# A change to a kernel

A Trainium2 kernel in raw Bass. Each change is traced through the code before it is run; then its result is given, and at the end why.

## The inputs

From the reference program:

~~~python
D_MODEL = 1024
BATCH = 1
SEQ = 512
DEPTH = 2
N_META = 16
D_FF = 4 * D_MODEL
GDN_HEADS = 4
GDN_DK = 128
GDN_DV = 128
GDN_CONV = 4
GDN_CHUNK = 64
SB_HEADS = 8
SB_DH = 64
SB_BLOCK = 128
HG_HEADS = 8
HG_DK = D_MODEL // HG_HEADS
HG_DV = D_MODEL // HG_HEADS
HG_CHUNK = 64
N_EVEN = (DEPTH + 1) // 2
N_ODD = DEPTH // 2
DN_ALPHA = float((2 * DEPTH) ** 0.25)
DN_BETA = float((8 * DEPTH) ** -0.25)
LN_EPS = 1e-5
RMS_EPS = 1e-6
L2_EPS = 1e-6
GDN_QK_W = GDN_HEADS * GDN_DK
GDN_V_W = GDN_HEADS * GDN_DV
SB_W = SB_HEADS * SB_DH
AB_SPLITS = (GDN_QK_W, GDN_QK_W, GDN_V_W, GDN_V_W, GDN_HEADS, GDN_HEADS, SB_W, SB_W, SB_W)
AB_IN = sum(AB_SPLITS)
AB_OUT_IN = GDN_V_W + SB_W
HG_K_W = HG_HEADS * HG_DK
HG_V_W = HG_HEADS * HG_DV
C_SPLITS = (HG_K_W, HG_K_W, HG_V_W, HG_V_W)
C_IN = sum(C_SPLITS)
kernel_name = "hybrid_gdn_stickbreak_hgrn2_deepnorm"
_drawn_inputs = setup_inputs
def setup_inputs(seed: int = 0) -> dict:
    key = jax.random.key(seed)
    ks = jax.random.split(key, 18)
    nrm = lambda k, shape, scale: jax.random.normal(k, shape, jnp.float32) * scale
    x = nrm(ks[0], (BATCH, SEQ, D_MODEL), 1.0)
    meta_tokens = nrm(ks[1], (N_META, D_MODEL), 1.0)
    ab_w_in = nrm(ks[2], (N_EVEN, D_MODEL, AB_IN), D_MODEL ** -0.5)
    ab_conv_w = nrm(ks[3], (N_EVEN, GDN_CONV, 2 * GDN_QK_W + GDN_V_W), GDN_CONV ** -0.5)
    ab_a_log = jnp.log(jax.random.uniform(ks[4], (N_EVEN, GDN_HEADS), jnp.float32, 1.0, 16.0))
    dt = jnp.exp(jax.random.uniform(ks[5], (N_EVEN, GDN_HEADS), jnp.float32, math.log(1e-3), math.log(1e-1)))
    ab_dt_bias = dt + jnp.log(-jnp.expm1(-dt))
    ab_gnorm_g = 1.0 + nrm(ks[6], (N_EVEN, GDN_DV), 0.02)
    ab_w_out = nrm(ks[7], (N_EVEN, AB_OUT_IN, D_MODEL), (AB_OUT_IN ** -0.5) * DN_BETA)
    c_w_in = nrm(ks[8], (N_ODD, D_MODEL, C_IN), D_MODEL ** -0.5)
    c_lb_raw = nrm(ks[9], (DEPTH, HG_K_W), 0.1)
    c_gnorm_g = 1.0 + nrm(ks[10], (N_ODD, HG_DV), 0.02)
    c_w_out = nrm(ks[11], (N_ODD, HG_V_W, D_MODEL), (HG_V_W ** -0.5) * DN_BETA)
    ln_mix_g = 1.0 + nrm(ks[12], (DEPTH, D_MODEL), 0.02)
    ln_mix_b = nrm(ks[13], (DEPTH, D_MODEL), 0.02)
    mlp_w1 = nrm(ks[14], (DEPTH, D_MODEL, D_FF), D_MODEL ** -0.5)
    mlp_w2 = nrm(ks[15], (DEPTH, D_FF, D_MODEL), (D_FF ** -0.5) * DN_BETA)
    ln_ffn_g = 1.0 + nrm(ks[16], (DEPTH, D_MODEL), 0.02)
    ln_ffn_b = nrm(ks[17], (DEPTH, D_MODEL), 0.02)
    return {"x": x, "meta_tokens": meta_tokens, "ab_w_in": ab_w_in, "ab_conv_w": ab_conv_w,
            "ab_a_log": ab_a_log, "ab_dt_bias": ab_dt_bias, "ab_gnorm_g": ab_gnorm_g, "ab_w_out": ab_w_out,
            "c_w_in": c_w_in, "c_lb_raw": c_lb_raw, "c_gnorm_g": c_gnorm_g, "c_w_out": c_w_out,
            "ln_mix_g": ln_mix_g, "ln_mix_b": ln_mix_b, "mlp_w1": mlp_w1, "mlp_w2": mlp_w2,
            "ln_ffn_g": ln_ffn_g, "ln_ffn_b": ln_ffn_b}
def setup_inputs(seed=0):
    import zlib
    import numpy as np
    out = dict(_drawn_inputs(seed))
    spreads = {}
    factors = {'meta_tokens': 3.397,
     'ab_a_log': 3.828,
     'ab_gnorm_g': 23.311,
     'c_lb_raw': 8.0,
     'c_gnorm_g': 22.654}
    for name, (base, spread) in spreads.items():
        noise = np.random.default_rng([zlib.crc32(name.encode()), seed]).standard_normal(out[name].shape)
        drawn = base * np.exp(spread * noise) if base else spread * noise
        out[name] = jnp.asarray(drawn.astype(out[name].dtype))
    for name, factor in factors.items():
        out[name] = (out[name] * factor).astype(out[name].dtype)
    return out
~~~

## The kernel

This version passes the check below. Parts that the changes do not touch are left out, as marked.

~~~python
from contextlib import ExitStack
import concourse.bass as bass
from concourse import mybir
ALU = mybir.AluOpType
ACT = mybir.ActivationFunctionType
F32 = mybir.dt.float32
F32R = mybir.dt.float32r
BF16 = mybir.dt.bfloat16
P = 128
D = 1024
KT = D // P
SEQ, N_META = 512, 16
T = SEQ + N_META
HALF = T // 2
N_FULL = T // P
TAIL = T - N_FULL * P
DEPTH = 2
GH = 4
SH, SD = 8, 64
HH = 8
COLS = 256
ALPHA = float((2 * DEPTH) ** 0.25)
LN_EPS, RMS_EPS, L2_EPS = 1e-5, 1e-6, 1e-6
EXP_LN = "natural_log_exp_and_others"
LEVELS = [1, 2, 4, 8, 16, 32, 64]
NEG = -1e30
C_GE, C_SUFFIX, C_NEG, C_LEVEL = 0, P, 2 * P, 3 * P
C_SEL = C_LEVEL + len(LEVELS) * P
C_ALL = C_SEL + GH * P
P_LNG, P_LNB = 0, 4 * KT
P_CONV = 8 * KT
P_LB = P_CONV + 12 * 4
P_GN = P_LB + 2 * HH
P_ALL = P_GN + 2
ZW = 1376
Z_PARTS = [(0, 0, 512, 0), (1, 128, 400, 512), (0, 512, 16, 912), (4, 512, 16, 928),
           (2, 256, 272, 944), (3, 384, 160, 1216)]
Z_BANKS = [(0, 0, 512), (1, 512, 432), (2, 944, 432)]
QPAD = T + 16
KH = T - P
FILLED = 3
STEPS = 2 * KT
N_CONST_LOADS = 6
PHASES = [("qkv", 6), ("z0", 2), ("qk", 4), ("v0", 2), ("out0", 4), ("mlp0", 32),
          ("f", 4), ("v1", 4), ("q1", 4), ("z1", 4), ("out1", 4), ("mlp1", 32)]
N_STAGES = sum(n for _, n in PHASES)
def _counts():
    at, stages, feature, evacs = {}, 0, 0, 1
    for name, n in PHASES:
        at[name] = (stages, feature, evacs)
        stages += n
        if name not in ("v0", "v1"):
            feature += n
            evacs += n // 2 + n // 4 if name.startswith("mlp") else n
    at["end"] = (stages, feature, evacs)
    return at
AT = _counts()
def z_where(col):
    for bank, first, n in Z_BANKS:
        if first <= col < first + n:
            return bank, col - first
def z_runs(tile, q0, q1):
    return [(c + max(s, q0) - s, max(s, q0), min(s + n, q1) - max(s, q0))
            for j, s, n, c in Z_PARTS if j == tile and max(s, q0) < min(s + n, q1)]
class Signal:
    def __init__(self, sem, per=1, step=1):
        self.sem, self.per, self.step = sem, per, step
    def at(self, i, k=None):
        k = self.per - 1 if k is None else k
        return i * (self.per * self.step) + (k + 1) * self.step
class HeadSignal:
    def __init__(self, both, a, together):
        self.sem, self.both, self.a, self.together = both.sem, both, a, together
    def at(self, i, k=None):
        per = self.both.per // 2
        k = per - 1 if k is None else k
        return self.both.at(i, self.a * per + k if self.together else 2 * k + self.a)
class HeadBuffers:
    FIRST, SECOND = 3 * T + 5 * SEQ, 5 * SEQ + P + 4
    def __init__(self, first, second):
        self.b, self.k, self.e = (first[:, x * T:(x + 1) * T] for x in range(3))
        rest = first[:, 3 * T:self.FIRST]
        self.ee, self.kt = (rest[:, x * 2 * SEQ:(x + 1) * 2 * SEQ].rearrange("p (s t) -> p s t", s=2) for x in range(2))
        self.qt = rest[:, 4 * SEQ:5 * SEQ].rearrange("p (s t) -> p s t", s=2)
        self.scores, kh_turned, states, self.kh = (second[:, x * SEQ:(x + 1) * SEQ] for x in range(4))
        self.kh_turned, self.states = (x.rearrange("p (c t) -> p c t", c=4) for x in (kh_turned, states))
        self.v = second[:, 4 * SEQ:5 * SEQ + P].rearrange("p (c t) -> p c t", c=5)
        self.decay = second[:, 5 * SEQ + P:5 * SEQ + P + 3]
def hybrid_trunk(nc, h_in, wstream, wgate, consts, hmasks, params, gate_params, out):
    ctx = ExitStack()
    with ctx:
        def levels(n):
            return [(x, x + 1) for x, m in enumerate(LEVELS[1:]) if 2 * m <= n]
        def sb(name, shape, dt=F32, c=ctx):
            return c.enter_context(nc.sbuf_tensor(name, shape, dt))
        def sig(name, per=1, step=1):
            return Signal(ctx.enter_context(nc.semaphore(name)), per, step)
        def head_sigs(name, per=1, together=False):
            both = sig(name, 2 * per)
            return [HeadSignal(both, a, together) for a in range(2)]
        PS = ctx.enter_context(nc.psum_tensor("banks", [P, 8, 512], F32))
# ... lines 102 to 110 left out
        ident = sb("ident", [P, P])
# ... lines 112 to 116 left out
        ones = sb("ones", [P, P])
        ones_d = sb("ones_d", [P, P])
        ones_h = sb("ones_h", [P, P])
        small = sb("small", [P, 4])
        eps_ln, eps_rms = small[:, 0:1], small[:, 1:2]
        gp = sb("gp", [GH, 3])
        lbt = sb("lbt", [P, 8, HH])
        lb, one_minus_lb = lbt[:, 0, :], lbt[:, 1, :]
        m0 = ExitStack()
        qkv = sb("qkv", [P, 12, T], c=m0)
        zqk = sb("zqk", [P, 3 * GH, T], c=m0)
        z0, qk = zqk[:, 0:GH, :], zqk[:, GH:3 * GH, :]
        con = sb("con", [P, C_ALL], c=m0)
        mask_in = qkv[:, 0:5, :].rearrange("p c (a t) -> p (c a) t", a=2)
        ge_mask = con[:, C_GE:C_GE + P]
        suffix = con[:, C_SUFFIX:C_SUFFIX + P]
        def level_mask(n, l):
            return con[0:n, C_LEVEL + l * P:C_LEVEL + l * P + n]
        def heads(ap, n):
            return ap.rearrange("p (o n) -> p o n", o=1).broadcast_to((n, GH, n))
        def sel_of(a):
            return con[0:GH, C_SEL + a * P:C_SEL + (a + 1) * P]
        ga = ExitStack()
        wg = sb("wg", [P, KT, 36], c=ga)
        beta = sb("beta", [GH, T], c=ga)
        gcum = sb("gcum", [GH, T], c=ga)
        colg = sb("colg", [P, N_FULL + 1, 2, GH], c=ga)
        cv = ExitStack()
        conv_in = sb("conv_in", [P, 2, T + 3], c=cv)
        conv_acc = sb("conv_acc", [P, 2, T], c=cv)
        nrm_a = sb("nrm_a", [P, 2, 2, T], c=cv)
        gtmp = sb("gtmp", [GH, 3, T], c=cv)
        cv.close()
        lp = ExitStack()
        kS, qS, vS, GB, BB, DM, MT, TT, TM, XS, AT0, KD, VB, EG, SS = (
            sb(n, [P, GH, P], c=lp) for n in ("kS", "qS", "vS", "GB", "BB", "DM", "MT", "TT", "TM", "XS", "AT0",
                                              "KD", "VB", "EG", "SS"))
        RR, VN = GB, MT
        ML = sb("ML", [P, 2, GH, P], c=lp)
        gsm = sb("gsm", [P, 6, GH], c=lp)
        gcol, bcol, gdiff, kd4, eg4, nb4 = (gsm[:, x, :] for x in range(6))
        gsel = sb("gsel", [GH, 2, P], c=lp)
        lp.close()
        ga.close()
        at = ExitStack()
        vt = sb("vt", [P, 5, SH * SD], c=at)
        sq_k = sb("sq_k", [P, 640], c=at)
        sq_q = sb("sq_q", [P, QPAD], c=at)
        sq_v = sb("sq_v", [P, 5, P], c=at)
        zs = sb("zs", [P, 2, ZW], c=at)
        sp = sb("sp", [P, 2, ZW], c=at)
        at.close()
        nb = ExitStack()
        nrm_b = sb("nrm_b", [P, 2, 2, T], c=nb)
        nb.close()
        m0.close()
        ln = ExitStack()
        rstd = sb("rstd", [P, T], c=ln)
        lnsq = sb("lnsq", [P, 2, T], c=ln)
        ln.close()
        ml = ExitStack()
        hid_hi = sb("hid_hi", [P, 16, T], F32R, c=ml)
        hid_lo = sb("hid_lo", [P, 16, T], F32R, c=ml)
        relu = sb("relu", [P, 2, T], c=ml)
# ... lines 181 to 249 left out
        r_made = sig("r_made")
        a_made = sig("a_made")
        vnew_done = sig("vnew_done")
        vnew_copied = sig("vnew_copied")
        qd_made = sig("qd_made")
        kd_made = sig("kd_made")
        o_done = sig("o_done")
        kv_done = sig("kv_done")
        o_copied = sig("o_copied")
        pair_staged = sig("pair_staged")
        z_done = sig("z_done", 2)
        softplus_made = sig("softplus_made", 2)
        z_copied = sig("z_copied", 2)
        suffix_done = sig("suffix_done", 2)
        weights_made = sig("weights_made", 2)
        values_staged = sig("values_staged")
        values_done = sig("values_done", 2)
        pair_free = sig("pair_free")
        gdn_lo_made = sig("gdn_lo_made", GH)
        level_taken = head_sigs("level_taken", 8)
        level_product = head_sigs("level_product", 7)
        diag_product = head_sigs("diag_product")
        kh_made = head_sigs("kh_made")
        kh_turned = head_sigs("kh_turned")
        kh_copied = head_sigs("kh_copied")
# ... lines 275 to 329 left out
        block = ctx.enter_context(nc.Block())
        def part(ap, m, which):
            return ap.rearrange("p (b s r) -> p b s r", s=2, r=m)[:, :, which, :]
        def halves(ap):
            return ap.rearrange("p (a t) -> p a t", a=2)
        def pair(m):
            return PS[:, 2 * m:2 * m + 2, 0:HALF]
        @block.sync
        def _(sp_):
            def load_stage(n, u):
                sp_.dma_start(w_raw[:, u, :], wstream[n]).then_inc(w_loaded[u].sem, 16)
# ... lines 341 to 353 left out
            def split_hi(n, u, first, round_):
                pool.wait_ge(w_loaded[u].sem, w_loaded[u].at(round_))
                if not first:
                    pool.wait_ge(stage_done.sem, n - 1)
                pool.sem_inc(pool_waited.sem, 1)
                pool.tensor_scalar(w_hi[:, u, :], w_raw[:, u, :], 1.0, 0.0, ALU.mult, ALU.add).then_inc(w_hi_made.sem, 1)
            def split_lo(n, u):
                pool.wait_ge(w_hi_made.sem, w_hi_made.at(n))
                pool.tensor_tensor(w_lo[:, u, :], w_raw[:, u, :], w_hi[:, u, :].bitcast(F32),
                                   ALU.subtract).then_inc(w_lo_made.sem, 1)
            def split(n, u, first, round_):
                split_hi(n, u, first, round_)
                split_lo(n, u)
            def split_rounds(a, b):
                with pool.Fori(a, b) as i:
                    for u in range(2):
                        split(i * 2 + u, u, False, i)
# ... lines 371 to 373 left out
            def mask_level(i, n, l):
                pool.wait_ge(m_made.sem, m_made.at(i))
                if l > 1:
                    pool.wait_ge(x_done.sem, x_done.at(i, l - 2))
                pool.tensor_tensor(ML[0:n, l % 2, :, 0:n], MT[0:n, :, 0:n], heads(level_mask(n, l + 1), n),
                                   ALU.mult).then_inc(level_masked.sem, 1)
# ... lines 380 to 408 left out
        def _(pe):
# ... lines 410 to 426 left out
            def x_tile(k):
                return x_hi[:, k, :], x_lo[:, k, :]
            def project(name, rounds, fresh=None):
                n0, _, e0 = AT[name]
                if fresh is not None:
                    for u in range(2):
                        stage_fm(n0 + u, u, x_tile, e0 + u, fresh=fresh if u == 0 else None)
                with pe.Fori(0 if fresh is None else 1, rounds) as i:
                    for u in range(2):
                        stage_fm(i * 2 + (n0 + u), u, x_tile, i * 2 + (e0 + u))
# ... lines 437 to 461 left out
            def head_norm_sums(r, groups, sq, weight):
                for g in range(groups):
                    pe.wait_ge(norm_squared.sem, norm_squared.at(r + g))
                    if g > 1:
                        pe.wait_ge(norm_logged.sem, norm_logged.at(r + g - 2))
                    for a in range(2):
                        for j in range(2):
                            mm = pe.matmul(PS[:, 4 * (g % 2) + 2 * a + j, 0:HALF], weight[:, :],
                                           sq[:, g % 2, a, j * HALF:(j + 1) * HALF], start=True, stop=True)
                    mm.then_inc(norm_summed.sem, 1)
                pe.wait_ge(norm_logged.sem, norm_logged.at(r + groups - 1))
# ... lines 473 to 522 left out
            def gdn_chunk(i, n, last, filled):
                n0, _, e0 = AT["z0"]
                def fill(s0, s1):
                    if not filled:
                        return
                    for step in range(s0, s1):
# ... lines 529 to 540 left out
                        if k == KT - 1:
                            mm.then_inc(tile_done[m].sem, 1)
                def each(bank, lhs, rhs, width=P, rows=n, signal=None, start=True, stop=True):
                    for a in range(GH):
                        mm = pe.matmul(PS[0:rows, bank, a * P:a * P + width], lhs(a), rhs(a), start=start, stop=stop)
                    if signal is not None:
                        mm.then_inc(signal.sem, 1)
# ... lines 548 to 609 left out
            project_tokens("v0", v_tile_done0, v_evacuated0, 1, 0)
            def scores(i, a, first=False):
                if a == 0:
                    pe.wait_ge(pair_staged.sem, pair_staged.at(i))
                if not first:
                    pe.wait_ge(logits_made.sem, logits_made.at(i - 1, a))
                rows = slice(a * SD, (a + 1) * SD)
                for j, q0, cnt, col in Z_PARTS:
                    bank, c = z_where(col)
                    diag = q0 == j * P
                    mm = pe.matmul(PS[:, 3 * a + bank, c:c + cnt], sq_k[rows, j * P:(j + 1) * P],
                                   sq_q[rows, q0:q0 + cnt], start=True, stop=not diag)
                    if diag:
                        w = min(P, cnt)
                        mm = pe.matmul(PS[:, 3 * a + bank, c:c + w], ident_b[:, :], neg_b[:, 0:w],
                                       start=False, stop=True)
                mm.then_inc(z_done.sem, 1)
            def suffix_sums(i, a):
                pe.wait_ge(softplus_made.sem, softplus_made.at(i, a))
                for j, q0, cnt, col in Z_PARTS:
                    bank, c = z_where(col)
                    later = [(r, q, m) for jj in range(j + 1, 5) for r, q, m in z_runs(jj, q0, q0 + cnt)]
                    mm = pe.matmul(PS[:, 3 * a + bank, c:c + cnt], suffix[:, :], sp[:, a, col:col + cnt],
                                   start=True, stop=not later)
                    for x, (r, q, m) in enumerate(later):
                        mm = pe.matmul(PS[:, 3 * a + bank, c + q - q0:c + q - q0 + m], ones[:, :],
                                       sp[:, a, r:r + m], start=False, stop=x == len(later) - 1)
                mm.then_inc(suffix_done.sem, 1)
            def weighted_values(i, a):
                if a == 0:
                    pe.wait_ge(pair_free.sem, pair_free.at(i))
                    pe.wait_ge(values_staged.sem, values_staged.at(i))
                pe.wait_ge(weights_made.sem, weights_made.at(i, a))
                rows = slice(a * SD, (a + 1) * SD)
                for bank, qa, qb in ((6, 0, 512), (7, 512, T)):
                    runs = [(j, r, q, m) for j in range(5) for r, q, m in z_runs(j, qa, qb)]
                    for x, (j, r, q, m) in enumerate(runs):
                        mm = pe.matmul(PS[rows, bank, q - qa:q - qa + m], sq_v[:, j, rows], sp[:, a, r:r + m],
                                       start=x == 0, stop=x == len(runs) - 1)
                mm.then_inc(values_done.sem, 1)
            scores(0, 0, True)
            scores(0, 1, True)
            with pe.Fori(0, SH // 2 - 1) as i:
                suffix_sums(i, 0)
                suffix_sums(i, 1)
                for a in range(2):
                    scores(i + 1, a)
                    weighted_values(i, a)
            for a in range(2):
                suffix_sums(SH // 2 - 1, a)
            for a in range(2):
                weighted_values(SH // 2 - 1, a)
            pe.wait_ge(pair_free.sem, pair_free.at(SH // 2))
            head_norm_sums(4, 2, nrm_b, ones_h)
            pe.wait_ge(gdn_lo_made.sem, gdn_lo_made.at(0))
            project("out0", 2)
            layer_norm_sums(0, "mlp0")
            mlp("mlp0", 0, 1)
            layer_norm_sums(1, "f")
            project("f", 2, 2)
# ... lines 670 to 675 left out
                def chunk(c):
                    return slice(N_META + c * P, N_META + (c + 1) * P)
# ... lines 678 to 727 left out
        def _(act):
            def hold():
                act.sem_inc(act_waited.sem, 1)
            def from_tile(m, n, f, dst, func):
                act.wait_ge(tile_done[m].sem, (n if m else f) + 1)
                hold()
                act.activation(halves(dst), pair(m), func).then_inc(evac[m].sem, 1)
            def evacuate(name, rounds, dst, func):
                n0, f0, _ = AT[name]
                with act.Fori(0, rounds) as i:
                    for u in range(2):
                        for m in range(2):
                            from_tile(m, i * 2 + (n0 + u), i * 2 + (f0 + u), dst[:, i * 4 + (2 * u + m), :], func)
            def evacuate_tokens(name, v_done, v_evac, rounds, dst):
                n0 = AT[name][0]
                with act.Fori(0, rounds) as i:
                    for u in range(2):
                        for j in range(5):
# ... lines 746 to 751 left out
                            act.activation(dst[0:rows, j, bass.ds(i * (2 * COLS) + u * COLS, COLS)],
                                           PS[0:rows, j, 0:COLS],
                                           ACT.Copy).then_inc(v_evac.sem, 1)
            def head_norms(r, groups, src, buf):
                for g in range(groups + 1):
                    if g < groups:
# ... lines 758 to 761 left out
                    if g:
# ... lines 763 to 766 left out
                        act.wait_ge(norm_logged.sem, norm_logged.at(r + g - 1))
                        act.activation(buf[:, b, :, :], buf[:, b, :, :], ACT.Exp, scale=-0.5).then_inc(norm_scaled.sem, 1)
            def layer_norm(r):
                for k in range(KT):
# ... lines 771 to 776 left out
                act.wait_ge(ln_logged.sem, ln_logged.at(r))
                act.activation(rstd[:, :], rstd[:, :], ACT.Exp, scale=-0.5).then_inc(ln_rstd_made.sem, 1)
                for k in range(KT):
                    act.wait_ge(ln_scaled.sem, ln_scaled.at(r, k))
                    col = P_LNB + r * KT + k
                    dst, done = (x_hi, x_hi_made) if r < 3 else (h, out_ready)
                    act.activation(dst[:, k, :], h[:, k, :], ACT.Identity, bias=par[:, col:col + 1]).then_inc(done.sem, 1)
            def mlp(name, r):
                n0, f0, _ = AT[name]
                for hf in range(2):
                    with act.Fori(0, 4) as i:
                        for u in range(2):
                            for m in range(2):
                                t = i * 4 + (2 * u + m)
                                from_tile(m, i * 2 + (n0 + 16 * hf + u), i * 2 + (f0 + 16 * hf + u), relu[:, m, :], ACT.Relu)
                                act.wait_ge(hidden_squared.sem, hidden_squared.at(r * 2 + hf, t))
                                hold()
                                act.activation(hid_hi[:, t, :], sqr[:, m, :],
                                               ACT.Copy).then_inc(hidden_hi_made.sem, 1)
            for dst, src in ((con[:], consts[:, P:]), (ident[:], consts[:, 0:P]), (mask_in, hmasks),
                             (par[:], params), (gp[:, 0:2], gate_params)):
                act.dma_start(dst, src).then_inc(consts_loaded.sem, 16)
            act.wait_ge(wg_cleared.sem, wg_cleared.at(0))
            act.dma_start(wg[:, :, 0:GH], wgate[0]).then_inc(wgate_loaded.sem, 16)
            act.dma_start(wg[:, :, 32:32 + GH], wgate[1]).then_inc(wgate_loaded.sem, 16)
            act.wait_ge(consts_loaded.sem, consts_loaded.at(N_CONST_LOADS - 1))
            for k in range(KT):
                act.activation(x_hi[:, k, :], h[:, k, :], ACT.Copy).then_inc(x_hi_made.sem, 1)
            act.wait_ge(consts_made.sem, consts_made.at(0))
            n0, f0, _ = AT["qkv"]
            with act.Fori(0, 3) as i:
                for u in range(2):
# ... lines 809 to 815 left out
            act.preload_act_table_set(EXP_LN)
            act.activation(gp[:, 2:3], gp[:, 0:1], ACT.Exp).then_inc(rate_made.sem, 1)
            act.activation(lbt[:, 6, :], lbt[:, 3, :], ACT.Exp)
            act.activation(lbt[:, 7, :], lbt[:, 4, :], ACT.Exp).then_inc(lb_exp.sem, 1)
            act.wait_ge(decay_logit_made.sem, decay_logit_made.at(0))
            act.activation(gtmp[:, 1, :], gtmp[:, 0, :], ACT.Abs).then_inc(gate_soft.sem, 1)
            act.wait_ge(gate_soft.sem, gate_soft.at(0, 0))
            act.activation(gtmp[:, 1, :], gtmp[:, 1, :], ACT.Exp, scale=-1.0).then_inc(gate_soft.sem, 1)
            act.wait_ge(gate_soft.sem, gate_soft.at(0, 1))
            act.activation(gtmp[:, 1, :], gtmp[:, 1, :], ACT.Ln, bias=small[0:GH, 2:3]).then_inc(gate_soft.sem, 1)
# ... lines 826 to 833 left out
            def gdn_chunk(i, n, last, filled):
                n0, f0, _ = AT["z0"]
                def take_tile(half):
                    if filled:
                        u, m = half // 2, half % 2
                        from_tile(m, i * 2 + (n0 + u), i * 2 + (f0 + u), zqk[:, i * 4 + half, :], ACT.Copy)
# ... lines 840 to 846 left out
                rows = PS[:, 4, :].rearrange("p (h t) -> p h t", h=GH)[:, :, 0:n]
                act.activation(GB[:, :, 0:n], rows, ACT.Copy).then_inc(gb_made.sem, 1)
                act.wait_ge(state_ready.sem, state_ready.at(i))
                act.activation(EG[:, :, 0:n], rows, ACT.Exp).then_inc(eg_made.sem, 1)
                act.wait_ge(beta_rows_done.sem, beta_rows_done.at(i))
                rows = PS[:, 5, :].rearrange("p (h t) -> p h t", h=GH)[:, :, 0:n]
                act.activation(BB[:, :, 0:n], rows, ACT.Copy).then_inc(bb_made.sem, 1)
                act.wait_ge(gdiff_made.sem, gdiff_made.at(i))
                act.activation(kd4[0:n], gdiff[0:n], ACT.Exp, scale=-1.0)
                act.activation(eg4[0:n], gcol[0:n], ACT.Exp).then_inc(col_decay_made.sem, 1)
                act.wait_ge(dm_exponent.sem, dm_exponent.at(i))
                act.activation(DM[0:n, :, 0:n], DM[0:n, :, 0:n], ACT.Exp).then_inc(dm_exp.sem, 1)
                act.wait_ge(t_turned.sem, t_turned.at(i))
                bank = [PS[0:n, b, :].rearrange("p (h t) -> p h t", h=GH) for b in range(8)]
                act.activation(TM[0:n, :, 0:n], bank[6][:, :, 0:n], ACT.Copy).then_inc(t_first.sem, 1)
                for l, _ in levels(n):
                    act.wait_ge(x_done.sem, x_done.at(i, l))
                    act.activation(XS[0:n, :, 0:n], bank[7][:, :, 0:n], ACT.Copy).then_inc(x_copied.sem, 1)
                    if l % 2:
                        take_tile(l // 2)
                act.wait_ge(vnew_done.sem, vnew_done.at(i))
                act.activation(VN[0:n, :, :], bank[7], ACT.Copy).then_inc(vnew_copied.sem, 1)
                act.wait_ge(o_done.sem, o_done.at(i))
                o = PS[:, 4, :].rearrange("p (h t) -> p h t", h=GH)[:, :, 0:n]
# ... lines 871 to 874 left out
                gdn_chunk(i, P, False, True)
            gdn_chunk(FILLED, P, False, False)
            gdn_chunk(N_FULL, TAIL, True, False)
            act.activation(z0, z0, ACT.Silu)
            act.wait_ge(pads_cleared.sem, pads_cleared.at(0))
            evacuate_tokens("v0", v_tile_done0, v_evacuated0, 1, vt)
            act.preload_act_table_set(EXP_LN)
            def stage_pair(i):
                act.activation(sq_k[:, 0:T], qk[:, i + GH, :], ACT.Copy)
                act.activation(sq_q[:, 0:T], qk[:, i, :], ACT.Copy).then_inc(pair_staged.sem, 1)
            def stage_values(i):
                act.activation(sq_v[:, :, :], vt[:, :, bass.ds(i * P, P)], ACT.Copy).then_inc(values_staged.sem, 1)
            def softplus(i, a, first=False):
                act.wait_ge(z_copied.sem, z_copied.at(i, a))
                if not first:
                    act.wait_ge(values_done.sem, values_done.at(i - 1, a))
                act.activation(sp[:, a, :], zs[:, a, :], ACT.Abs).then_inc(z_abs.sem, 1)
                act.wait_ge(z_abs.sem, z_abs.at(i, a))
                act.activation(sp[:, a, :], sp[:, a, :], ACT.Exp, scale=-1.0).then_inc(z_exp.sem, 1)
                act.wait_ge(z_exp.sem, z_exp.at(i, a))
                act.activation(sp[:, a, :], sp[:, a, :], ACT.Ln, bias=small[:, 2:3]).then_inc(z_log.sem, 1)
            def weights(i, a):
                act.wait_ge(logits_made.sem, logits_made.at(i, a))
                act.activation(sp[:, a, :], zs[:, a, :], ACT.Exp).then_inc(weights_made.sem, 1)
            def pair_out(i):
                act.wait_ge(values_done.sem, values_done.at(i))
                hold()
                act.activation(x_hi[:, i + GH, 0:512], PS[:, 6, :], ACT.Copy)
                act.activation(x_hi[:, i + GH, 512:T], PS[:, 7, 0:TAIL], ACT.Copy).then_inc(pair_hi_made.sem, 1)
            stage_pair(0)
            stage_values(0)
            softplus(0, 0, True)
            softplus(0, 1, True)
            with act.Fori(0, SH // 2 - 1) as i:
                stage_pair(i + 1)
                weights(i, 0)
                weights(i, 1)
                softplus(i + 1, 0)
                softplus(i + 1, 1)
                pair_out(i)
                stage_values(i + 1)
            weights(SH // 2 - 1, 0)
            weights(SH // 2 - 1, 1)
            pair_out(SH // 2 - 1)
            def gate(g0, src, tiles, hi_made):
                for a in range(tiles):
                    act.wait_ge(norm_gated.sem, norm_gated.at(g0 + a // 2))
                    act.activation(x_hi[:, a, :], src[:, a, :], ACT.Copy).then_inc(hi_made.sem, 1)
            act.wait_ge(o_copied.sem, o_copied.at(N_FULL))
            head_norms(4, 2, qkv[:, 0:GH, :], nrm_b)
# ... lines 925 to 936 left out
            with act.Fori(0, HH // 2) as i:
# ... lines 938 to 944 left out
                for a, hb in enumerate(head_sets):
                    act.wait_ge(b_made[a].sem, b_made[a].at(i))
                    act.activation(hb.e, hb.b, ACT.Exp).then_inc(eb_made[a].sem, 1)
                for l in range(len(LEVELS)):
                    for a, hb in enumerate(head_sets):
                        act.wait_ge(level_exponent[a].sem, level_exponent[a].at(i, l))
                        act.activation(hb.ee[:, l % 2, :], hb.ee[:, l % 2, :], ACT.Exp).then_inc(level_exp[a].sem, 1)
                    if l == 0:
                        for a, hb in enumerate(head_sets):
                            act.wait_ge(kh_exponent[a].sem, kh_exponent[a].at(i))
                            act.activation(hb.kh[:, 0:KH], hb.kh[:, 0:KH], ACT.Exp, scale=-1.0).then_inc(kh_exp[a].sem, 1)
                    if l == 1:
                        for a, hb in enumerate(head_sets):
# ... lines 958 to 976 left out
        def _(dve):
            def hold():
                dve.sem_inc(dve_waited.sem, 1)
            def head_norms(r, groups, src, buf, scale):
                for g in range(groups):
                    x = src[:, 2 * g:2 * g + 2, :]
                    dve.wait_ge(norm_scaled.sem, norm_scaled.at(r + g))
                    dve.scalar_tensor_tensor(x, x, scale(g), buf[:, g % 2, :, :], ALU.mult,
                                             ALU.mult).then_inc(norm_applied.sem, 1)
            def gate(r, g0, groups, src, buf, z, gain, hi_made, lo_made):
                for g in range(groups + 1):
                    if g < groups:
# ... lines 989 to 1000 left out
            def add_residual(m, n, f, tile, scale):
                dve.wait_ge(tile_done[m].sem, (n if m else f) + 1)
                hold()
                dve.scalar_tensor_tensor(halves(h[:, tile, :]), halves(h[:, tile, :]), scale, pair(m),
                                         ALU.mult, ALU.add).then_inc(evac[m].sem, 1)
            def clear_sum():
                dve.memset(ln_sum[:, :], 0.0).then_inc(ln_partial.sem, 1)
            def add_to_sum(r, m, evacuated, tile):
                dve.wait_ge(evac[m].sem, evacuated)
                dve.wait_ge(ln_partial.sem, ln_partial.at(r, tile))
                hold()
                dve.tensor_tensor(ln_sum[:, :], ln_sum[:, :], h[:, tile, :], ALU.add).then_inc(ln_partial.sem, 1)
            def out_projection(name, r):
                n0, f0, e0 = AT[name]
                clear_sum()
                with dve.Fori(0, 2) as i:
                    for u in range(2):
                        for m in range(2):
                            add_residual(m, i * 2 + (n0 + u), i * 2 + (f0 + u), i * 4 + (2 * u + m), ALPHA)
                            add_to_sum(r, m, i * 2 + (e0 + u + 1), i * 4 + (2 * u + m))
# ... lines 1021 to 1083 left out
            L = [lbt[:, x, :] for x in range(8)]
# ... lines 1085 to 1120 left out
            for c in range(N_FULL + 1):
                n = min(P, T - c * P)
                dve.tensor_tensor_scan(gcum[:, c * P:c * P + n], ones[0:GH, 0:n], gtmp[:, 0, c * P:c * P + n], 0.0,
                                       ALU.mult, ALU.add).then_inc(gcum_made.sem, 1)
            head_norms(0, 4, qkv, nrm_a, lambda g: P ** -0.5 if g < 2 else 1.0)
            dve.wait_ge(norm_applied.sem, norm_applied.at(3))
            dve.memset(SS[:, :, :], 0.0).then_inc(state_ready.sem, 1)
            def gdn_chunk(i, n, last, filled):
# ... lines 1129 to 1140 left out
                dve.wait_ge(dm_made.sem, dm_made.at(i))
                dve.tensor_tensor(MT[0:n, :, 0:n], bank[6][:, :, 0:n], DM[0:n, :, 0:n], ALU.mult).then_inc(m_made.sem, 1)
                dve.wait_ge(m_made.sem, m_made.at(i, 0))
                dve.wait_ge(bb_made.sem, bb_made.at(i))
# ... lines 1145 to 1147 left out
                dve.wait_ge(m_first.sem, m_first.at(i))
                dve.tensor_tensor(TT[0:n, :, 0:n], heads(ident[0:n, 0:n], n), XS[0:n, :, 0:n], ALU.subtract).then_inc(tt_first.sem, 1)
                dve.wait_ge(qk_done.sem, qk_done.at(i))
                dve.tensor_tensor(AT0[0:n, :, 0:n], bank[7][:, :, 0:n], DM[0:n, :, 0:n], ALU.mult).then_inc(a_made.sem, 1)
                dve.wait_ge(col_decay_made.sem, col_decay_made.at(i))
                dve.wait_ge(k_turned.sem, k_turned.at(i))
# ... lines 1154 to 1163 left out
                for l, _ in lv:
                    if l < len(lv) - 1:
# ... lines 1166 to 1168 left out
                        else:
                            dve.wait_ge(t_updated.sem, t_updated.at(i, l - 1))
                        dve.tensor_tensor(TM[0:n, :, 0:n], TM[0:n, :, 0:n], bank[4][:, :, 0:n], ALU.subtract).then_inc(t_updated.sem, 1)
                    dve.wait_ge(p2_done.sem, p2_done.at(i, l))
                    if l == 0:
                        dve.wait_ge(tt_first.sem, tt_first.at(i))
                    else:
                        dve.wait_ge(tt_updated.sem, tt_updated.at(i, l - 1))
                    dve.tensor_tensor(TT[0:n, :, 0:n], TT[0:n, :, 0:n], bank[5][:, :, 0:n], ALU.subtract).then_inc(tt_updated.sem, 1)
                dve.wait_ge(ks_done.sem, ks_done.at(i))
                dve.wait_ge(vb_made.sem, vb_made.at(i))
# ... lines 1180 to 1198 left out
            tail = [r.rearrange("p (b t) -> p b t", b=2) for r in (zs[:, 0, 512:ZW], zs[:, 1, 512:ZW])]
            def copy_scores(i, a, first=False):
                dve.wait_ge(z_done.sem, z_done.at(i, a))
                if not first:
                    dve.wait_ge(weights_made.sem, weights_made.at(i - 1, a))
                dve.tensor_scalar(zs[:, a, 0:512], PS[:, 3 * a, :], SD ** -0.5, None, ALU.mult)
                dve.tensor_scalar(tail[a], PS[:, 3 * a + 1:3 * a + 3, 0:432], SD ** -0.5, None,
                                  ALU.mult).then_inc(z_copied.sem, 1)
            def softplus(i, a):
                dve.wait_ge(z_log.sem, z_log.at(i, a))
                dve.wait_ge(z_copied.sem, z_copied.at(i, a))
                dve.scalar_tensor_tensor(sp[:, a, :], zs[:, a, :], 0.0, sp[:, a, :], ALU.max,
                                         ALU.add).then_inc(softplus_made.sem, 1)
            def logits(i, a):
                dve.wait_ge(suffix_done.sem, suffix_done.at(i, a))
                dve.tensor_tensor(zs[:, a, 0:512], zs[:, a, 0:512], PS[:, 3 * a, :], ALU.subtract)
                dve.tensor_tensor(tail[a], tail[a], PS[:, 3 * a + 1:3 * a + 3, 0:432],
                                  ALU.subtract).then_inc(logits_made.sem, 1)
            def pair_out(i):
                dve.wait_ge(pair_hi_made.sem, pair_hi_made.at(i))
                hold()
                dve.tensor_tensor(x_lo[:, i + GH, 0:512], PS[:, 6, :], x_hi[:, i + GH, 0:512].bitcast(F32), ALU.subtract)
                dve.tensor_tensor(x_lo[:, i + GH, 512:T], PS[:, 7, 0:TAIL], x_hi[:, i + GH, 512:T].bitcast(F32),
                                  ALU.subtract).then_inc(pair_free.sem, 1)
            for a in range(2):
                copy_scores(0, a, True)
            for a in range(2):
                softplus(0, a)
            with dve.Fori(0, SH // 2 - 1) as i:
                logits(i, 0)
                logits(i, 1)
                copy_scores(i + 1, 0)
                copy_scores(i + 1, 1)
                softplus(i + 1, 0)
                softplus(i + 1, 1)
                pair_out(i)
            logits(SH // 2 - 1, 0)
            logits(SH // 2 - 1, 1)
            pair_out(SH // 2 - 1)
            gate(4, 0, 2, qkv, nrm_b, z0, par[:, P_GN:P_GN + 1], gdn_hi_made, gdn_lo_made)
            out_projection("out0", 0)
            layer_norm(0, "mlp0")
            mlp("mlp0", 0)
            layer_norm(1, "f")
            L = [lbt[:, x, :] for x in range(8)]
            dve.wait_ge(lb_exp.sem, lb_exp.at(0))
            steps = [(L[5], L[6], L[7], ALU.add), None, (L[6], L[6], L[5], ALU.mult), (L[7], L[7], L[5], ALU.mult),
                     (L[7], L[6], L[7], ALU.add), (L[0], L[7], L[6], ALU.subtract), None]
# ... lines 1247 to 1256 left out
            with dve.Fori(0, 2) as i:
                for u in range(2):
                    for m in range(2):
# ... lines 1260 to 1262 left out
                        dve.tensor_scalar(fg[:, t, :], fg[:, t, :], lbt[:, 1, bass.ds(t, 1)], lbt[:, 0, bass.ds(t, 1)],
                                          ALU.mult, ALU.add).then_inc(f_made.sem, 1)
            dve.wait_ge(f_made.sem, f_made.at(HH - 1))
            for m in range(2):
# ... lines 1267 to 1271 left out
            with dve.Fori(0, HH // 2) as i:
                def take(a, hb, l):
                    m = LEVELS[l]
                    def blocks(ap):
                        return ap.rearrange("p (b r) -> p b r", r=m)
                    dve.wait_ge(level_product[a].sem, level_product[a].at(i, l))
                    dve.wait_ge(level_taken[a].sem, level_taken[a].at(i, l))
                    hold()
                    dve.copy_predicated(part(hb.scores, m, 1), blocks(hmask[:, l, 0:SEQ // 2]),
                                        blocks(PS[:, 2 * a + l % 2, 0:SEQ // 2])).then_inc(level_taken[a].sem, 1)
                for a, hb in enumerate(head_sets):
                    dve.wait_ge(logf_made[a].sem, logf_made[a].at(i))
                    for c in range(N_FULL + 1):
                        t0, t1 = (N_META + (c - 1) * P, N_META + c * P) if c else (0, N_META)
                        dve.tensor_tensor_scan(hb.b[:, t0:t1], ones[:, 0:t1 - t0], hb.e[:, t0:t1], 0.0,
                                               ALU.mult, ALU.add).then_inc(b_made[a].sem, 1)
                    dve.tensor_scalar(hb.k, fg[:, i * 2 + a, :], -1.0, 1.0, ALU.mult, ALU.add).then_inc(k_made[a].sem, 1)
                for a, hb in enumerate(head_sets):
                    dve.wait_ge(b_made[a].sem, b_made[a].at(i))
# ... lines 1291 to 1302 left out
                for l, m in enumerate(LEVELS):
                    for a, hb in enumerate(head_sets):
# ... lines 1305 to 1312 left out
                        dve.tensor_tensor(hb.qt[:, l % 2, :].rearrange("p (b r) -> p b r", r=m),
                                          part(q1[:, i * 2 + a, N_META:T], m, 1),
                                          part(hb.ee[:, l % 2, :], m, 1), ALU.mult).then_inc(level_scaled[a].sem, 1)
                    for a, hb in enumerate(head_sets):
                        if l == 0:
# ... lines 1318 to 1339 left out
def _columns(a):
    return a.reshape(-1, P).T
def kernel(x, meta_tokens, ab_w_in, ab_conv_w, ab_a_log, ab_dt_bias, ab_gnorm_g, ab_w_out, c_w_in, c_lb_raw,
# ... lines 1343 to 1348 left out
    def stages(w):
        k, n = w.shape
        return w.reshape(k // D, KT, P, n // COLS, COLS).transpose(3, 0, 2, 1, 4).reshape(-1, P, KT * COLS)
    def mlp(l):
        for half in range(2):
            yield stages(mlp_w1[l][:, half * 2048:(half + 1) * 2048])
            yield stages(mlp_w2[l][half * 2048:(half + 1) * 2048])
# ... lines 1356 to 1366 left out
    consts = np.concatenate([np.asarray(t, np.float32) for t in tables], 1)
    hmasks = np.zeros((P, 10, HALF), np.float32)
# ... lines 1369 to 1382 left out
    args = [nc.dram_tensor(k, v.shape, mybir.dt.from_np(v.dtype), kind="ExternalInput").ap() for k, v in arrays.items()]
    out = nc.dram_tensor("out", (KT, P, SEQ), F32, kind="ExternalOutput").ap()
# ... lines 1385 to 1389 left out
~~~

## The check

Each version is built for the chip and then run in the instruction-level simulator with its race detector on. The run must end, and the outputs must be finite and agree with the reference within bounds. A version can fail by a data race, a semaphore race, a deadlock, NaN or inf, wrong values, a read of memory that it has not written, or a refusal by the build. The simulator fills memory that was never written with NaN and refuses most reads of bytes that still belong to an earlier tile. The race detector takes semaphore waits and drains, with what follows from them, as order. Queue order serves between TensorE's matmuls and transposes, except in the row-tile case below; on another engine it does not order a compute instruction's write after an earlier compute instruction's read, whatever the distance. It also counts as data races, when nothing orders them, two engines on one PSUM bank and 32-partition quadrant, reads included; two matmuls from different row tiles of one tiling mode into one bank and quadrant; and two Pool instructions in which different Q7 cores both read or both write the same 16 partitions, the cores being counted from each operand's start partition. A wait on an engine's compute instruction covers its earlier compute instructions. Most reads of SBUF or PSUM bytes last written under another tensor's name are refused, padding included.

## Change 1, to the kernel above

~~~diff
--- before.py
+++ after.py
@@ -24,9 +24,9 @@
 EXP_LN = "natural_log_exp_and_others"
 LEVELS = [1, 2, 4, 8, 16, 32, 64]
 NEG = -1e30
-C_GE, C_SUFFIX, C_NEG, C_LEVEL = 0, P, 2 * P, 3 * P
-C_SEL = C_LEVEL + len(LEVELS) * P
-C_ALL = C_SEL + GH * P
+C_GE, C_SUFFIX, C_NEG, C_SHARED = 0, P, 2 * P, 3 * P
+C_LEVEL, C_SEL = 0, len(LEVELS) * P
+C_GDN = C_SEL + GH * P
 P_LNG, P_LNB = 0, 4 * KT
 P_CONV = 8 * KT
 P_LB = P_CONV + 12 * 4
@@ -35,12 +35,13 @@
 ZW = 1376
 Z_PARTS = [(0, 0, 512, 0), (1, 128, 400, 512), (0, 512, 16, 912), (4, 512, 16, 928),
            (2, 256, 272, 944), (3, 384, 160, 1216)]
+Z_LAST = 928
 Z_BANKS = [(0, 0, 512), (1, 512, 432), (2, 944, 432)]
 QPAD = T + 16
 KH = T - P
 FILLED = 3
 STEPS = 2 * KT
-N_CONST_LOADS = 6
+N_CONST_LOADS = 7
 PHASES = [("qkv", 6), ("z0", 2), ("qk", 4), ("v0", 2), ("out0", 4), ("mlp0", 32),
           ("f", 4), ("v1", 4), ("q1", 4), ("z1", 4), ("out1", 4), ("mlp1", 32)]
 N_STAGES = sum(n for _, n in PHASES)
@@ -59,6 +60,7 @@
     for bank, first, n in Z_BANKS:
         if first <= col < first + n:
             return bank, col - first
+LATER = {3: (384, ZW - 160), 2: (256, ZW - 160 - 272), 1: (128, ZW - 160 - 272 - 400)}
 def z_runs(tile, q0, q1):
     return [(c + max(s, q0) - s, max(s, q0), min(s + n, q1) - max(s, q0))
             for j, s, n, c in Z_PARTS if j == tile and max(s, q0) < min(s + n, q1)]
@@ -126,17 +128,18 @@
         qkv = sb("qkv", [P, 12, T], c=m0)
         zqk = sb("zqk", [P, 3 * GH, T], c=m0)
         z0, qk = zqk[:, 0:GH, :], zqk[:, GH:3 * GH, :]
-        con = sb("con", [P, C_ALL], c=m0)
+        con = sb("con", [P, C_SHARED], c=m0)
         mask_in = qkv[:, 0:5, :].rearrange("p c (a t) -> p (c a) t", a=2)
         ge_mask = con[:, C_GE:C_GE + P]
         suffix = con[:, C_SUFFIX:C_SUFFIX + P]
         def level_mask(n, l):
-            return con[0:n, C_LEVEL + l * P:C_LEVEL + l * P + n]
+            return gdn_con[0:n, C_LEVEL + l * P:C_LEVEL + l * P + n]
         def heads(ap, n):
             return ap.rearrange("p (o n) -> p o n", o=1).broadcast_to((n, GH, n))
         def sel_of(a):
-            return con[0:GH, C_SEL + a * P:C_SEL + (a + 1) * P]
+            return gdn_con[0:GH, C_SEL + a * P:C_SEL + (a + 1) * P]
         ga = ExitStack()
+        gdn_con = sb("gdn_con", [P, C_GDN], c=ga)
         wg = sb("wg", [P, KT, 36], c=ga)
         beta = sb("beta", [GH, T], c=ga)
         gcum = sb("gcum", [GH, T], c=ga)
@@ -165,6 +168,7 @@
         sq_v = sb("sq_v", [P, 5, P], c=at)
         zs = sb("zs", [P, 2, ZW], c=at)
         sp = sb("sp", [P, 2, ZW], c=at)
+        wt = sb("wt", [P, 2, ZW], c=at)
         at.close()
         nb = ExitStack()
         nrm_b = sb("nrm_b", [P, 2, 2, T], c=nb)
@@ -259,6 +263,7 @@
         pair_staged = sig("pair_staged")
         z_done = sig("z_done", 2)
         softplus_made = sig("softplus_made", 2)
+        later_summed = sig("later_summed", 6)
         z_copied = sig("z_copied", 2)
         suffix_done = sig("suffix_done", 2)
         weights_made = sig("weights_made", 2)
@@ -626,14 +631,21 @@
                 mm.then_inc(z_done.sem, 1)
             def suffix_sums(i, a):
                 pe.wait_ge(softplus_made.sem, softplus_made.at(i, a))
-                for j, q0, cnt, col in Z_PARTS:
+                for j, q0, cnt, col in sorted(Z_PARTS, key=lambda part: -part[0]):
                     bank, c = z_where(col)
-                    later = [(r, q, m) for jj in range(j + 1, 5) for r, q, m in z_runs(jj, q0, q0 + cnt)]
+                    q, end = max(q0, (j + 1) * P), q0 + cnt
+                    later = q < end
                     mm = pe.matmul(PS[:, 3 * a + bank, c:c + cnt], suffix[:, :], sp[:, a, col:col + cnt],
                                    start=True, stop=not later)
-                    for x, (r, q, m) in enumerate(later):
-                        mm = pe.matmul(PS[:, 3 * a + bank, c + q - q0:c + q - q0 + m], ones[:, :],
-                                       sp[:, a, r:r + m], start=False, stop=x == len(later) - 1)
+                    if later and j == 3:
+                        mm = pe.matmul(PS[:, 3 * a + bank, c + q - q0:c + end - q0], ones[:, :],
+                                       sp[:, a, Z_LAST:Z_LAST + end - q], start=False, stop=True)
+                    elif later:
+                        first, at = LATER[j + 1]
+                        if q0 == j * P:
+                            pe.wait_ge(later_summed.sem, later_summed.at(i, 3 * a + 2 - j))
+                        mm = pe.matmul(PS[:, 3 * a + bank, c + q - q0:c + end - q0], ones[:, :],
+                                       wt[:, a, at + q - first:at + end - first], start=False, stop=True)
                 mm.then_inc(suffix_done.sem, 1)
             def weighted_values(i, a):
                 if a == 0:
@@ -644,7 +656,7 @@
                 for bank, qa, qb in ((6, 0, 512), (7, 512, T)):
                     runs = [(j, r, q, m) for j in range(5) for r, q, m in z_runs(j, qa, qb)]
                     for x, (j, r, q, m) in enumerate(runs):
-                        mm = pe.matmul(PS[rows, bank, q - qa:q - qa + m], sq_v[:, j, rows], sp[:, a, r:r + m],
+                        mm = pe.matmul(PS[rows, bank, q - qa:q - qa + m], sq_v[:, j, rows], wt[:, a, r:r + m],
                                        start=x == 0, stop=x == len(runs) - 1)
                 mm.then_inc(values_done.sem, 1)
             scores(0, 0, True)
@@ -652,9 +664,10 @@
             with pe.Fori(0, SH // 2 - 1) as i:
                 suffix_sums(i, 0)
                 suffix_sums(i, 1)
-                for a in range(2):
-                    scores(i + 1, a)
-                    weighted_values(i, a)
+                scores(i + 1, 0)
+                scores(i + 1, 1)
+                weighted_values(i, 0)
+                weighted_values(i, 1)
             for a in range(2):
                 suffix_sums(SH // 2 - 1, a)
             for a in range(2):
@@ -793,7 +806,7 @@
                                 hold()
                                 act.activation(hid_hi[:, t, :], sqr[:, m, :],
                                                ACT.Copy).then_inc(hidden_hi_made.sem, 1)
-            for dst, src in ((con[:], consts[:, P:]), (ident[:], consts[:, 0:P]), (mask_in, hmasks),
+            for dst, src in ((con[:], consts[:, P:P + C_SHARED]), (gdn_con[:], consts[:, P + C_SHARED:]), (ident[:], consts[:, 0:P]), (mask_in, hmasks),
                              (par[:], params), (gp[:, 0:2], gate_params)):
                 act.dma_start(dst, src).then_inc(consts_loaded.sem, 16)
             act.wait_ge(wg_cleared.sem, wg_cleared.at(0))
@@ -884,10 +897,8 @@
                 act.activation(sq_q[:, 0:T], qk[:, i, :], ACT.Copy).then_inc(pair_staged.sem, 1)
             def stage_values(i):
                 act.activation(sq_v[:, :, :], vt[:, :, bass.ds(i * P, P)], ACT.Copy).then_inc(values_staged.sem, 1)
-            def softplus(i, a, first=False):
+            def softplus(i, a):
                 act.wait_ge(z_copied.sem, z_copied.at(i, a))
-                if not first:
-                    act.wait_ge(values_done.sem, values_done.at(i - 1, a))
                 act.activation(sp[:, a, :], zs[:, a, :], ACT.Abs).then_inc(z_abs.sem, 1)
                 act.wait_ge(z_abs.sem, z_abs.at(i, a))
                 act.activation(sp[:, a, :], sp[:, a, :], ACT.Exp, scale=-1.0).then_inc(z_exp.sem, 1)
@@ -895,7 +906,7 @@
                 act.activation(sp[:, a, :], sp[:, a, :], ACT.Ln, bias=small[:, 2:3]).then_inc(z_log.sem, 1)
             def weights(i, a):
                 act.wait_ge(logits_made.sem, logits_made.at(i, a))
-                act.activation(sp[:, a, :], zs[:, a, :], ACT.Exp).then_inc(weights_made.sem, 1)
+                act.activation(wt[:, a, :], zs[:, a, :], ACT.Exp).then_inc(weights_made.sem, 1)
             def pair_out(i):
                 act.wait_ge(values_done.sem, values_done.at(i))
                 hold()
@@ -903,8 +914,8 @@
                 act.activation(x_hi[:, i + GH, 512:T], PS[:, 7, 0:TAIL], ACT.Copy).then_inc(pair_hi_made.sem, 1)
             stage_pair(0)
             stage_values(0)
-            softplus(0, 0, True)
-            softplus(0, 1, True)
+            softplus(0, 0)
+            softplus(0, 1)
             with act.Fori(0, SH // 2 - 1) as i:
                 stage_pair(i + 1)
                 weights(i, 0)
@@ -1209,6 +1220,22 @@
                 dve.wait_ge(z_copied.sem, z_copied.at(i, a))
                 dve.scalar_tensor_tensor(sp[:, a, :], zs[:, a, :], 0.0, sp[:, a, :], ALU.max,
                                          ALU.add).then_inc(softplus_made.sem, 1)
+            def sum_later(i, a, first=False):
+                dve.wait_ge(softplus_made.sem, softplus_made.at(i, a))
+                if not first:
+                    dve.wait_ge(values_done.sem, values_done.at(i - 1, a))
+                own = {j: (q0, cnt, col) for j, q0, cnt, col in Z_PARTS if q0 == j * P and j}
+                for j in (3, 2, 1):
+                    q0, cnt, col = own[j]
+                    at = LATER[j][1]
+                    if j == 3:
+                        n, src = T - 4 * P, sp[:, a, Z_LAST:Z_LAST + T - 4 * P]
+                    else:
+                        n, src = own[j + 1][1], wt[:, a, LATER[j + 1][1]:LATER[j + 1][1] + own[j + 1][1]]
+                        dve.wait_ge(later_summed.sem, later_summed.at(i, 3 * a + 2 - j))
+                    dve.tensor_copy(wt[:, a, at:at + P], sp[:, a, col:col + P])
+                    dve.tensor_tensor(wt[:, a, at + P:at + P + n], sp[:, a, col + P:col + P + n], src,
+                                      ALU.add).then_inc(later_summed.sem, 1)
             def logits(i, a):
                 dve.wait_ge(suffix_done.sem, suffix_done.at(i, a))
                 dve.tensor_tensor(zs[:, a, 0:512], zs[:, a, 0:512], PS[:, 3 * a, :], ALU.subtract)
@@ -1224,13 +1251,16 @@
                 copy_scores(0, a, True)
             for a in range(2):
                 softplus(0, a)
+                sum_later(0, a, True)
             with dve.Fori(0, SH // 2 - 1) as i:
                 logits(i, 0)
                 logits(i, 1)
                 copy_scores(i + 1, 0)
                 copy_scores(i + 1, 1)
                 softplus(i + 1, 0)
+                sum_later(i + 1, 0)
                 softplus(i + 1, 1)
+                sum_later(i + 1, 1)
                 pair_out(i)
             logits(SH // 2 - 1, 0)
             logits(SH // 2 - 1, 1)
~~~

### Trace

1. The diff, hunk by hunk.
- Constants: `con` shrinks to `C_SHARED` = 384 columns. Level masks (0 to 896) and selectors (896 to 1408) move to a new numbering, `C_GDN` = 1408.
- `Z_LAST = 928`; `N_CONST_LOADS` goes from 6 to 7.
- `LATER`: {3: (384, 1216), 2: (256, 944), 1: (128, 544)}.
- `gdn_con` is allocated first in `ga`; `level_mask` and `sel_of` read it.
- `wt` [P, 2, 1376] is added at the end of `at`.
- New semaphore `later_summed`, six increments per trip.
- `suffix_sums`: parts in descending tile order, at most one `ones` matmul per part, reading `sp` (j = 3) or `wt` (j < 3).
- `weighted_values` reads `wt`; the PE loop runs both `scores` before both `weighted_values`.
- ACT: the constant load is split in two; `softplus` drops its `values_done` wait; `weights` writes `wt`.
- DVE: new `sum_later`, called after each `softplus`.

2. Do the split constants still line up? The table after `ident` was three 128-column blocks, then 7 level blocks, then 4 selectors. `consts[:, P:P + C_SHARED]` carries the three, and `consts[:, P + C_SHARED:]` carries 11·128 = 1408 columns, the width of `gdn_con`. One more `dma_start` increments `consts_loaded`, and `consts_loaded.at(N_CONST_LOADS - 1)` now counts seven. The loop shows five before and six after; the sixth of the old count is a load in left-out lines. This closes.

3. Can `gdn_con` be overwritten too early? `at` reuses the `ga` bytes, and `vt` covers bytes 0 to 10240 of that region, with `gdn_con` at 0 to 5632. ACT writes `vt` in `evacuate_tokens` after its last `gdn_chunk`, in which it waits `x_done.at(i, l)`, `beta_rows_done` and `o_done`. Through `level_masked` these should follow the Pool's mask reads, but the PE lines of `gdn_chunk` and the lines that clear the pads are left out. No fault is visible there.

4. Space. Printed growth at the `at` peak: `wt` adds 11008 bytes, `con` loses 5632. The old peak of `con` plus the later stacks was 7168 + 5536 + 35936 = 48640 bytes, during `lp`; the new is 1536 + 50560 = 52096, so the peak grows by 3456 bytes. The permanent tensors are partly in left-out lines, so the total cannot be formed. A refusal remains possible but is not shown.

5. `softplus` loses `values_done`. It protected `sp` from being overwritten while `weighted_values` read it. That reader now reads `wt`, so the remaining PE readers of `sp` are the suffix matmuls. ACT runs `weights(i, a)` first, which waits `logits_made`, behind `suffix_done`. DVE's own reads of `sp` in `sum_later(i, a)` precede `logits(i, a)` in time because `suffix_sums` waits the last `later_summed`. This closes for both a.

6. Cross-engine counts of `later_summed`: per = 6, so trip i covers 6i+1 to 6i+6. For a = 0, j = 3, 2, 1 give 6i+1, +2, +3; a = 1 gives +4, +5, +6. DVE, before j = 2, waits `at(i, 3a)`, its j = 3 sum; before j = 1 it waits `at(i, 3a + 1)`. PE for j = 2 waits `at(i, 3a)`, for j = 1 `at(i, 3a + 1)`, for j = 0 `at(i, 3a + 2)`. The part (0, 512, 16, 912) has no wait of its own but follows (0, 0, 512, 0) in the stable sort, on PE's queue. No cycle: DVE needs `softplus_made` and the earlier `values_done`, and PE gives `weighted_values(i - 1)` before `suffix_sums(i)`. This closes.

7. Are the extents in `sum_later` right? `own` is {1: (128, 400, 512), 2: (256, 272, 944), 3: (384, 160, 1216), 4: (512, 16, 928)}.
- j = 3: at = 1216, n = 528 − 512 = 16. The copy writes `wt` 1216:1344; the add writes 1344:1360 from `sp` 1344:1360 and `sp` 928:944.
- Tile 3's part spans q 384 to 544, sixteen past T, in 160 columns. Columns 1360:1376 are its padding, and neither instruction writes them.
- j = 2: at = 944, n = `own[j + 1][1]` = `own[3][1]` = 160. The copy writes 944:1072. The add writes 1072:1232 from `sp` 1072:1232 and src = `wt` 1216:1376.

8. Has anything written `wt` 1360:1376 before that read? On the first call, `sum_later(0, 0, True)`, the only earlier `wt` writes are the j = 3 pair, up to 1360, and the j = 2 copy, 944:1072. `weights(0, 0)`, which writes all 1376 columns, waits `logits_made.at(0, 0)`, which needs `suffix_done`, which needs these very sums. So it comes later on any schedule. The bytes lie in the part of SBUF that `lp` used: `wt` begins at 39552 of the stack, column 1360 is at 44992, inside `ML` (41888 to 45984, taking the printed sizes without gaps). They were last written as `ML`, or never; either way the read is of bytes not written under `wt`. The read is of 160 columns with no branch to shorten it. This is a failure on the first trip.

9. The same instruction's width has a second effect. Tile 2 has 272 columns, but 128 + 160 = 288, so the add also writes `wt` 1216:1232, the first sixteen of tile 3's sums. PE's j = 2 matmul reads `wt` 1216:1360 after waiting only for the j = 3 increment, `at(i, 3a)`. Nothing orders that read with the j = 2 write, so it is also a data race, and the values there would be wrong. It involves the very instruction whose read is already refused.

10. j = 1: n = `own[2][1]` = 272, src = `wt` 944:1216, output 672:944, and 128 + 272 = 400 matches tile 1. PE for j = 0 reads 544:928 and 928:944. These are consistent, so the fault is confined to j = 2, where the padded 160 replaces 144.

11. Legality of the rest: `tensor_copy` and `tensor_tensor` on DVE over SBUF F32, all 128 partitions, are ordinary. `scores(i + 1, 1)` moved ahead of `weighted_values(i, 0)` uses banks 3 to 5, against banks 6 and 7, and its `logits_made` wait stands. `weights(i, a)` overwrites `wt` after `logits_made`, so after PE's suffix reads.

12. Weighing: the unwritten read in step 8 is certain on the first j = 2 sum. The race of step 9 belongs to the same instruction, and PE's read may precede or follow it. A build refusal for space cannot be excluded but rests on unseen lines. The forecast is a refused read of `wt` columns 1360 to 1376.

Verdict before the run: it reads memory that it has not written, or goes out of bounds (chance of passing: 4 in 100).

### Result

The version read memory that it had not written, or went out of bounds.

~~~text
RuntimeError: Attempt to read data for sbuf tensor wt (id: 60) accessed memory that's potentially conflicting with
  - ML (line 97, 
~~~

## Trying a fix

Steps 7 and 8 found this fault: the refused read of `wt`, with `ML` as the conflicting tensor, matches columns 1360:1376 in the j = 2 add, whose `own[3][1]` is the padded 160 instead of 144. The message is cut after "line 97," and gives no columns. Step 9's race has the same cause.

~~~diff
--- before.py
+++ after.py
@@ -634,5 +634,5 @@
                 for j, q0, cnt, col in sorted(Z_PARTS, key=lambda part: -part[0]):
                     bank, c = z_where(col)
-                    q, end = max(q0, (j + 1) * P), q0 + cnt
+                    q, end = max(q0, (j + 1) * P), min(q0 + cnt, T)
                     later = q < end
                     mm = pe.matmul(PS[:, 3 * a + bank, c:c + cnt], suffix[:, :], sp[:, a, col:col + cnt],
@@ -1229,8 +1229,9 @@
                     q0, cnt, col = own[j]
                     at = LATER[j][1]
+                    n = T - (j + 1) * P
                     if j == 3:
-                        n, src = T - 4 * P, sp[:, a, Z_LAST:Z_LAST + T - 4 * P]
+                        src = sp[:, a, Z_LAST:Z_LAST + n]
                     else:
-                        n, src = own[j + 1][1], wt[:, a, LATER[j + 1][1]:LATER[j + 1][1] + own[j + 1][1]]
+                        src = wt[:, a, LATER[j + 1][1]:LATER[j + 1][1] + n]
                         dve.wait_ge(later_summed.sem, later_summed.at(i, 3 * a + 2 - j))
                     dve.tensor_copy(wt[:, a, at:at + P], sp[:, a, col:col + P])
~~~

The widths become 16, 144 and 272, so the j = 2 add reads `wt` 1216:1360 and writes only 1072:1216, which removes both the refused read and the race. The cap in `suffix_sums` keeps tile 3's `ones` matmul to the 16 real columns of tile 4, as before the change. No count or size changes. The remaining risk is a second fault in the reuse of `ML` and `SS` bytes or behind left-out lines; the build itself got through. Chance of passing: 88 in 100.

The patched version passed the check.

The pass confirms that sums of 16, 144 and 272 columns read nothing unwritten and that the race detector reports no race; the patched version was not run on a chip. This cures the fault: no wait is added and the running sums in `wt` stay. The cap in `suffix_sums` takes the padded width out of tile 3's `ones` matmul, but no run tested it alone, and this fault does not depend on it.

## Why change 1 failed

The rule, stated by the check, is that most reads of bytes last written under another tensor's name are refused, padding included. Before the change the suffix sums read only `sp`, whose 1376 columns per slot ACT's `Abs` had filled, and `z_runs` clipped tile 3 to q 384 to 528 for tile 2's sum.

Results on a chip could be wrong too (not run): the wide add also overwrites live tile 3 sums while PE may be reading them.

The trace in hindsight. Step 8 decided it, and its byte placement recounts correctly, 39552 + 4·1360 = 44992. Step 10 leaves out one more use of the padded width: with `end` at 544, PE's j = 3 `ones` matmul reads `sp` 928:960, of which the last sixteen columns are tile 2's; their products land only in the padding, q 528 to 544, so this is not the reported fault. Step 9's race on `wt` 1216:1232 is real by the code, though no run reported it; the patched version lacks it, since its j = 2 add ends at 1216. Step 4's doubt about space is settled, because the version got past the build into the run. Step 3 rested partly on left-out lines of `gdn_chunk` and the pad clearing; the patched version's pass supports it for the simulator only.

To carry over. When a running sum reuses a part's stored width as its count, compare that width with the valid columns the previous sum wrote. Here a padded 160 against 144 both read unwritten bytes and overran the next tile's live ones.
